# A change to a kernel

A Trainium2 kernel in raw Bass. Each change is traced through the code before it is run; then its result is given, and at the end why.

## The inputs

From the reference program:

~~~python
D_MODEL = 1024
BATCH = 1
SEQ = 128
DEPTH = 2
DEC_BATCH = 1
DEC_SEQ = 256
PAST_LEN = 128
GRID_W = 64
HEAD_DIM = 64
DIFF_HEADS = 4
GQA_HEADS = 8
GQA_KV_HEADS = 2
GQA_GROUP = GQA_HEADS // GQA_KV_HEADS
DIFF_WIDTH = DIFF_HEADS * 2 * HEAD_DIM
GQA_WIDTH = GQA_HEADS * HEAD_DIM
KV_WIDTH = GQA_KV_HEADS * HEAD_DIM
MIX_WIDTH = DIFF_WIDTH + GQA_WIDTH
IN_COLS = 3 * DIFF_WIDTH + GQA_WIDTH + 2 * KV_WIDTH
IN_SPLITS = (DIFF_WIDTH, 2 * DIFF_WIDTH, 3 * DIFF_WIDTH,
             3 * DIFF_WIDTH + GQA_WIDTH, 3 * DIFF_WIDTH + GQA_WIDTH + KV_WIDTH)
D_FF = 2816
N_EXPERTS = 8
TOP_K = 2
N_DENSE = (DEPTH + 1) // 2
N_MOE = DEPTH // 2
Q_BLOCK = 128
ROPE_THETA = 10000.0
EPS = 1e-6
DEEPNORM_ALPHA = (2 * DEPTH) ** 0.25
DEEPNORM_BETA = (8 * DEPTH) ** -0.25
kernel_name = "hybrid_diffusion_diffattn_gqa_moe_step"
~~~

The reference program's inputs, by name, type and shape:

~~~text
x_prompt: float32 [1, 128, 1024]
x_sample: float32 [1, 256, 1024]
cache_a_k: float32 [1, 2, 128, 4, 2, 64]
cache_a_v: float32 [1, 2, 128, 4, 128]
cache_b_k: float32 [1, 2, 128, 2, 64]
cache_b_v: float32 [1, 2, 128, 2, 64]
c: float32 [1, 1024]
c_ctx: float32 [1024]
w_ada: float32 [2, 1024, 6144]
b_ada: float32 [2, 6144]
w_in: float32 [2, 1024, 2304]
w_out: float32 [2, 1024, 1024]
diff_lambda: float32 [2, 4, 64]
diff_subln: float32 [2, 128]
qk_norm_gain: float32 [2, 2, 64]
ln_gain: float32 [2, 2, 1024]
ln_bias: float32 [2, 2, 1024]
w_ffn_gate: float32 [1, 1024, 2816]
w_ffn_up: float32 [1, 1024, 2816]
w_ffn_down: float32 [1, 2816, 1024]
w_router: float32 [1, 1024, 8]
w_moe_gate: float32 [1, 8, 1024, 2816]
w_moe_up: float32 [1, 8, 1024, 2816]
w_moe_down: float32 [1, 8, 2816, 1024]
~~~

## The kernel

This version passes the check below. Parts that the changes do not touch are left out, as marked.

~~~python
import math
from contextlib import ExitStack
import numpy as np
import concourse.bass as bass
from concourse import mybir
F32 = mybir.dt.float32
F32R = mybir.dt.float32r
I32 = mybir.dt.int32
ALU = mybir.AluOpType
ACT = mybir.ActivationFunctionType
AX = mybir.AxisListType.X
P = 128
# ... lines 13 to 15 left out
NT = 3
# ... lines 17 to 26 left out
NE = 8
# ... lines 28 to 67 left out
TABLE = 10
T_KIND, T_BASE, T_NEXT, T_ROW, T_EVEN, T_ODD = [TABLE * k for k in range(6)]
ROWS_MAX = 1248
STORES = 96
# ... lines 72 to 76 left out
def blocks_of(groups, tail, partner):
# ... lines 78 to 80 left out
    if partner:
        out.append((partner, P * groups + tail_tokens(tail), 2 * groups + (tail > 0), 1))
# ... lines 83 to 116 left out
SINGLES = [(0, 1, 0), (0, 2, 0), (1, 0, 0), (1, 1, 0), (1, 2, 0), (2, 0, 0), (2, 1, 0), (2, 2, 0), (3, 0, 0)]
VARIANTS = SINGLES + [(groups, tail, partner) for groups in (1, 2) for tail in range(3) for partner in (1, 2)]
# ... lines 119 to 156 left out
def build(nc, x_prompt, x_sample, cache_a_k, cache_a_v, cache_b_k, cache_b_v, c, c_ctx, w_ada,
# ... lines 158 to 161 left out
    with ctx:
# ... lines 163 to 226 left out
        ranks = sb("ranks", [P, 2, NE])
# ... lines 228 to 234 left out
        ahead_of = sb("ahead_of", [P, 2, NE])
        counted = sb("counted", [P, 4])
        alone = sb("alone", [P, 2, NE])
        table_f = sb("table_f", [P, 6, TABLE])
        sched = sb("sched", [P, 6 * TABLE], I32)
# ... lines 240 to 267 left out
        compared = small[:, 5 * NE * NE:7 * NE * NE].rearrange("p (n a e) -> p n a e", n=2, a=NE)
        in_turn = small[:, 7 * NE * NE:8 * NE * NE].rearrange("p (a e) -> p a e", a=NE)
        before = small[:, 8 * NE * NE:9 * NE * NE].rearrange("p (a e) -> p a e", a=NE)
# ... lines 271 to 362 left out
        rows_out = sem("rows_out")
# ... lines 364 to 430 left out
        def expert_loop(eng, at_top, run):
# ... lines 432 to 437 left out
            last = len(VARIANTS) - 1
            with nc.body(f"{name}_top", valid_engines=on):
                t = nc.snap(count, min_val=0, max_val=NE - 1)
                variant = eng.value_load(sched[0:1, bass.ds(t + T_KIND, 1)], min_val=0, max_val=last)
                def hint(lo, hi):
# ... lines 443 to 446 left out
                    with eng.If(variant < mid + 1):
                        hint(lo, mid)
                    with eng.If(variant > mid):
# ... lines 450 to 456 left out
            for k, (ng, tail, partner) in enumerate(VARIANTS):
                with nc.body(f"{name}_size{k}", valid_engines=on):
                    back = eng.mark_branch_hint_location()
                    top = NE - 2 if partner else NE - 1
                    run(nc.snap(count, min_val=0, max_val=top), ng, tail, partner)
                    nc.regs_alu(count, count, 2 if partner else 1, op=ALU.add)
# ... lines 463 to 468 left out
        def _(sp):
# ... lines 470 to 513 left out
            def experts_of(t):
                return [sp.value_load(sched[0:1, bass.ds(t + at, 1)], min_val=0, max_val=NE - 1)
# ... lines 516 to 527 left out
                then = experts_of(t + 1)
                for pos in range(RING):
                    freed(t, pos + GRANULES - RING)
                    load_granule(then, pos)
            now = experts_of(NE - 1)
            for pos in range(RING, GRANULES):
                freed(NE - 1, pos - RING)
                load_granule(now, pos)
            for i in range(NT):
                sp.wait_ge(out_ready[i], 1)
                dst = y_prompt[0] if i == 0 else y_sample[0][P * (i - 1):P * i, :]
                sp.dma_start(dst, x[:, i, :]).then_inc(y_stored, 16)
            sp.wait_ge(y_stored, 16 * NT)
        @block.gpsimd
        def _(pool):
            n_rstd = [0]
            def rstds(n, width):
                for _ in range(n):
                    n_rstd[0] += 1
                    pool.wait_ge(var_ready, n_rstd[0])
                    pool.tensor_tensor(rstd[:, 0:width], var_in[:, 0:width], neg_half[:, 0:width],
                                       ALU.pow).then_inc(rstd_ready, 1)
            def load_params(l):
                src = [(lam_in[:, :, :], diff_lambda[l].rearrange("a d -> (a d)").partition_broadcast(P)
                        .rearrange("p (a d) -> p a d", a=4)),
                       (subln[:, :], diff_subln[l].partition_broadcast(P)),
                       (qk_gain[:, :, :], qk_norm_gain[l].rearrange("a d -> (a d)").partition_broadcast(P)
                        .rearrange("p (a d) -> p a d", a=2)),
                       (cache_a[:, 0, :], cache_a_k[0, l].rearrange("t h c d -> t (h c d)")),
                       (cache_a[:, 1, :], cache_a_v[0, l].rearrange("t h d -> t (h d)")),
                       (cache_b[:, 0, :], cache_b_k[0, l].rearrange("t h d -> t (h d)")),
                       (cache_b[:, 1, :], cache_b_v[0, l].rearrange("t h d -> t (h d)"))]
                for dst, s in src:
                    pool.dma_start(dst, s).then_inc(params_loaded, 16)
            def load_ln(l, which):
                dst = ln_rows(2 * l + which)
                pool.dma_start(dst[0], ln_gain[l, which].partition_broadcast(P)).then_inc(ln_loaded, 16)
                pool.dma_start(dst[1], ln_bias[l, which].partition_broadcast(P)).then_inc(ln_loaded, 16)
            pool.memset(cond[:, :, :], 0.0).then_inc(pads_cleared, 1)
            pool.memset(bada[:, :], 0.0).then_inc(pads_cleared, 1)
            pool.dma_start(cond_raw[:, 0, :], c_ctx.rearrange("(p k) -> p k", k=KD)).then_inc(cond_loaded, 16)
            pool.dma_start(cond_raw[:, 1, :], c[0].rearrange("(p k) -> p k", k=KD)).then_inc(cond_loaded, 16)
            pool.wait_ge(pads_cleared, 2)
            pool.dma_start(bada[0:12, :], b_ada[0].rearrange("(j n) -> j n", n=512)).then_inc(bada_loaded, 16)
            pool.dma_start(cst[:, :], consts).then_inc(first_loaded, 16)
            pool.dma_start(x[:, 0, :], x_prompt[0]).then_inc(first_loaded, 16)
            pool.dma_start(x[:, 1:3, :], x_sample[0].rearrange("(i p) d -> p i d", p=P)).then_inc(first_loaded, 16)
            pool.dma_start(w_rt[:, :, :], w_router[0].rearrange("(k p) e -> p k e", p=P)).then_inc(router_loaded, 16)
            for l in range(DEPTH):
                if l == 0:
                    load_params(0)
                rstds(3, 8)
                rstds(3, 2)
                pool.wait_ge(post_done, 10 * l + 10)
                pool.wait_ge(qkv_copied, 15 * l + 15)
                pool.dma_start(new_a_k[0, l].rearrange("t h c d -> t (h c d)"), qkv[:, 0, AK:AV]).then_inc(stored, 16)
                pool.dma_start(new_a_v[0, l].rearrange("t h d -> t (h d)"), qkv[:, 0, AV:BQ]).then_inc(stored, 16)
                pool.dma_start(new_b_k[0, l].rearrange("t h d -> t (h d)"), qkv[:, 0, BK:BV]).then_inc(stored, 16)
                pool.dma_start(new_b_v[0, l].rearrange("t h d -> t (h d)"), qkv[:, 0, BV:COLS]).then_inc(stored, 16)
                rstds(3, 4)
                if l == 1:
                    for r0 in range(0, ROWS_MAX, P):
                        tall = min(P, ROWS_MAX - r0)
                        pool.dma_start(y_rows[r0:r0 + tall, :].rearrange("r (c f) -> r c f", f=P),
                                       cst[0:tall, C_ONES:C_ONES + P].unsqueeze(1).broadcast_to([tall, KD, P])
                                       ).then_inc(rows_cleared, 16)
                pool.wait_ge(oT_mm, 6 * l + 6)
                load_ln(l, 0)
                rstds(3, 1)
                pool.wait_ge(x_ready, 6 * l + 3)
                if l == 0:
                    pool.wait_ge(ada_mm, 12)
                    pool.dma_start(bada[0:12, :], b_ada[1].rearrange("(j n) -> j n", n=512)).then_inc(bada_loaded, 16)
                    pool.wait_ge(ada_expanded, 16)
                    load_ln(0, 1)
                    load_params(1)
                else:
                    pool.wait_ge(gather_mm, 16)
                if l == 0:
                    rstds(3, 1)
                else:
                    load_ln(1, 1)
            pool.wait_ge(rows_placed, 1)
            for when, dst, landed in ((0, early_rows, early_landed), (1, late_rows, late_landed)):
                pool.wait_ge(rows_out, STORES * (NE + when))
                for i in range(NT):
                    pool.indirect_dma_start(dst[:, i, :], None, y_rows[0:ROWS_MAX, :],
                                            bass.IndirectOffsetOnAxis(ap=row_at[:, when, i:i + 1], axis=0)
                                            ).then_inc(landed[i], 16)
            for i in range(NT):
                n_rstd[0] += 1
                pool.wait_ge(var_ready, n_rstd[0])
                pool.tensor_tensor(rstd[:, i:i + 1], var_in[:, i:i + 1], neg_half[:, i:i + 1],
                                   ALU.pow).then_inc(rstd_ready, 1)
                if i == 0:
                    pool.wait_ge(ln_loaded, 128)
                    pool.wait_ge(normed, 1)
                    pool.tensor_tensor(x[:, 0, :], x[:, 0, :], ln_par_end[0], ALU.mult).then_inc(gained_0, 1)
            pool.wait_ge(gained_0, 1)
            pool.tensor_tensor(x[:, 0, :], x[:, 0, :], ln_par_end[1], ALU.add).then_inc(out_ready[0], 1)
            pool.wait_ge(stored, 16 * 4 * DEPTH)
        @block.scalar
        def _(act):
            def copy_ada_row(l, j):
                a = 12 * l + j
                act.wait_ge(ada_mm, a + 1)
                if j >= 10:
                    dst = gate2_rows[:, j - 10, :]
                    if l:
                        act.wait_ge(ada_expanded, 16)
                else:
                    dst = ada_row[:, :]
                    if a:
                        act.wait_ge(ada_expanded, 16 * l + ada_expands_before(j))
                act.activation(dst, ps[:, piece_bank(l, j), :], ACT.Copy).then_inc(ada_row_copied, 1)
            def split_proj_weight(l, h):
                k, value, _, hi = proj_half(l, h)
                act.wait_ge(gu_landed[gu_slot[k]], gu_value[k])
                if h == PROJ_HALVES - 1:
                    act.wait_ge(s_mm, UNITS * (l + 1))
                elif h >= 3:
                    if (h - 3) % 2 == 0:
                        act.wait_ge(proj_half_used, 5 * l + (h - 3) // 2 + 1)
                    else:
                        act.wait_ge(qkv_mm, 15 * l + 3 * ((h - 3) // 2) + 3)
                elif l:
                    act.wait_ge(out_mm, 6 * l)
                act.activation(hi, value, ACT.Copy).then_inc(weight_hi, 1)
            def split_ffn_weight(q):
                ch, part = divmod(q, 3)
                value, _, hi = ffn_part(q)
                if part < 2:
                    k = dense_gu + ch
                    act.wait_ge(gu_landed[gu_slot[k]], gu_value[k])
                    if ch >= 2:
                        act.wait_ge(gu_mm, NT * (ch - 1))
                else:
                    act.wait_ge(d_landed[ch % D_SLOTS], 16 * (ch // D_SLOTS + 1))
                    if ch >= 2:
                        act.wait_ge(chunk_done, ch - 1)
                act.activation(hi, value, ACT.Copy).then_inc(weight_hi, 1)
            def copy_columns(j):
                act.wait_ge(ada_expanded, 16 + j + 1)
                act.activation(mod[:, j // 2, 4 * (j % 2):4 * (j % 2) + 4, :],
                               ps[:, piece_bank(1, j), 0:8].rearrange("p (k a) -> p k a", a=2), ACT.Identity,
                               bias=cst[:, C_ONES:C_ONES + 1] if j >= 2 else 0.0).then_inc(ada_exp_copied, 1)
            def modulate_tile(l, i):
                cd = min(i, 1)
                s, hi = (0, proj_in_hi) if l else (1, ffn_in_hi)
                act.wait_ge(x_turned, NT * l + i + 1)
                act.wait_ge(ada_exp_copied, 20 if l else 12)
                for kc in range(KD):
                    src = ps[:, 2 * i + kc // 4, P * (kc % 4):P * (kc % 4) + P]
                    ins = act.activation(hT[:, kc, P * i:P * i + P], src, ACT.Identity, bias=mod[:, 2 * s, kc, cd:cd + 1],
                                         scale=mod[:, 2 * s + 1, kc, cd:cd + 1])
                ins.then_inc(modulated, 1)
                act.wait_ge(modulated, NT * l + i + 1)
                act.activation(hi[:, :, P * i:P * i + P], hT[:, :, P * i:P * i + P], ACT.Copy).then_inc(input_hi, 1)
            def modulate(l, which):
                h = l
                hi = None if which else proj_in_hi
                for kc in range(KD):
                    if kc % 2:
                        if hi is not None:
                            act.wait_ge(hT_dve, 4 * h + kc // 2 + 1)
                            act.activation(hi[:, kc, :], hT[:, kc, :], ACT.Copy).then_inc(input_hi, 1)
# ... lines 694 to 856 left out
            act.wait_ge(sched_ready, 1).then_inc(rows_out, STORES)
            act.wait_ge(sched_ready, 1).then_inc(y_act, HELD)
            def expert(t, ng, tail, partner):
                turns = 2 if partner else 1
                s0 = t * STEPS + DENSE
                blocks = blocks_of(ng, tail, partner)
                steps = steps_of(blocks, partner > 0)
                _, ends = ends_of(steps, blocks)
                w = P * ng + tail_tokens(tail)
                if partner:
                    wp = tail_tokens(partner)
                    base1 = act.value_load(sched[0:1, bass.ds(t + (T_BASE + 1), 1)], min_val=0, max_val=SLOTS_PADDED - wp)
                if w > P:
                    base0 = act.value_load(sched[0:1, bass.ds(t + T_BASE, 1)], min_val=0, max_val=SLOTS_PADDED - w)
                if w > P or partner:
# ... lines 872 to 874 left out
                    if partner:
# ... lines 876 to 898 left out
                base2 = act.value_load(sched[0:1, bass.ds(t + T_NEXT, 1)], min_val=0, max_val=SLOTS_PADDED - P)
                act.activation(hT[:, :, 0:P], hT_all[:, :, bass.ds(base2, P)], ACT.Copy).then_inc(hTg_act, turns)
                rows = [act.value_load(sched[0:1, bass.ds(t + (T_ROW + role), 1)], min_val=0, max_val=ROWS_MAX)
                        for role in range(turns)]
                y0 = t * HELD + HELD * (turns - 1)
                act.wait_ge(rows_out, t * STORES + STORES)
# ... lines 905 to 920 left out
                left = STORES * turns
                for b, (kind, _, _, role) in enumerate(blocks):
# ... lines 923 to 925 left out
                    for c in range(P // tall):
                        act.dma_start(y_rows[bass.ds(row, tall), wide * c:wide * c + wide],
                                      y_sb[tall * c:tall * c + tall, b, wide * c:wide * c + wide]).then_inc(rows_out, 16)
                        left -= 16
                if left:
                    act.wait_ge(y_act, t * HELD + HELD * (turns + 1)).then_inc(rows_out, left)
# ... lines 932 to 937 left out
        def _(dve):
            chain = [0]
            n_rstd = [0]
            def link(ins):
                chain[0] += 1
                ins.then_inc(dve_step, 1)
                dve.wait_ge(dve_step, chain[0])
# ... lines 945 to 1227 left out
            for i in range(NT):
                other = logit[:, i, :].unsqueeze(1).broadcast_to([P, NE, NE])
                own = logit[:, i, :].unsqueeze(2).broadcast_to([P, NE, NE])
                dve.tensor_tensor(pr3[:, i], other, own, ALU.is_gt)
# ... lines 1232 to 1240 left out
            dve.tensor_scalar(chosen[:, :, :], place[:, :, :], 1.5, None, ALU.is_lt).then_inc(chosen_ready, 1)
# ... lines 1242 to 1249 left out
                k = HALF_ORDER[n]
                dve.wait_ge(hTok_hi, n + 1)
                dve.tensor_tensor(h_lo[:, k // 2, 512 * (k % 2):512 * (k % 2) + 512], ps[:, 1 + k, :],
                                  h_hi[:, k // 2, 512 * (k % 2):512 * (k % 2) + 512].bitcast(F32),
                                  ALU.subtract).then_inc(hTok_lo, 1)
            def gathered(m):
                dve.wait_ge(gather_mm, m + 1)
                dve.tensor_copy(hT_all[:, m % KD, HALF_SLOTS * (m // KD):HALF_SLOTS * (m // KD) + HALF_SLOTS],
                                ps[:, GATHER_BANKS[m % 4], 0:HALF_SLOTS]).then_inc(gather_dve, 1)
            for n in range(3):
                rows_rest(n)
            dve.wait_ge(prefix_mm, 1)
            levels = pairs[:, 0, 0:88].rearrange("p (e n) -> p e n", e=NE)
            link(dve.tensor_tensor(levels, ps[:, 0, 64:64 + NE].unsqueeze(2).broadcast_to([P, NE, 11]),
                                   cst[:, C_LEVEL:C_LEVEL + 11].unsqueeze(1).broadcast_to([P, NE, 11]), ALU.is_gt))
            link(dve.tensor_reduce(size[:, :], levels, AX, ALU.add))
            link(dve.tensor_scalar(size[:, :], size[:, :], 1.0, None, ALU.add))
            low3 = pairs[:, 1, 0:64].rearrange("p (e f) -> p e f", e=NE)
            link(dve.tensor_tensor(low3, size[:, :].unsqueeze(1).broadcast_to([P, NE, NE]),
                                   low.rearrange("p (e f) -> p e f", e=NE), ALU.mult))
            link(dve.tensor_reduce(base[:, :], low3, AX, ALU.add))
            link(dve.tensor_scalar(base[:, :], base[:, :], 32.0, None, ALU.mult))
            link(dve.scalar_tensor_tensor(out=slot_of[:, :, :], in0=ps[:, 0, 32:32 + NT * NE].rearrange("p (i e) -> p i e", i=NT),
                                          scalar=1.0, in1=base[:, :].unsqueeze(1).broadcast_to([P, NT, NE]),
                                          op0=ALU.add, op1=ALU.add))
            link(dve.tensor_tensor(slot_of[:, :, :], slot_of[:, :, :], chosen[:, :, :], ALU.mult))
            dve.tensor_reduce(where[:, :, 0:1].rearrange("p i a -> p (i a)"), slot_of[:, :, :], AX, ALU.add)
            link(dve.tensor_reduce(where[:, :, 1:2].rearrange("p i a -> p (i a)"), slot_of[:, :, :], AX, ALU.max))
            link(dve.tensor_tensor(where[:, :, 0:1], where[:, :, 0:1], where[:, :, 1:2], ALU.subtract))
            dve.tensor_scalar(where[:, :, 0:2], where[:, :, 0:2], -1.0, None, ALU.add).then_inc(where_ready, 1)
            dve.wait_ge(where_ready, 1)
            dve.wait_ge(hTok_mm, 6)
            for hf in range(2):
                iota = cst[:, C_IOTA:C_IOTA + HALF_SLOTS]
                if hf:
                    link(dve.tensor_scalar(where2[:, :, :], where[:, :, 0:2], -float(HALF_SLOTS), None, ALU.add))
                at = where2 if hf else where
                for i in range(NT):
                    ins = dve.tensor_scalar(pick_first[:, i, :], iota, at[:, i, 0:1], None, ALU.is_equal)
                link(ins)
                for i in range(NT):
                    ins = dve.scalar_tensor_tensor(out=pick[:, i, HALF_SLOTS * hf:HALF_SLOTS * hf + HALF_SLOTS], in0=iota,
                                                   scalar=at[:, i, 1:2], in1=pick_first[:, i, :],
                                                   op0=ALU.is_equal, op1=ALU.add)
                ins.then_inc(pick_ready, 1)
                dve.wait_ge(pick_ready, hf + 1)
                if hf == 0:
                    for n in range(3, 6):
                        rows_rest(n)
            gathered(1)
            gathered(3)
            some = cst[:, C_ORDER:C_ORDER + NE]
            order_of = cst[:, C_ORDER + NE:C_ORDER + 2 * NE]
            link(dve.tensor_scalar(groups[:, :], size[:, :], 2.5, None, ALU.is_gt))
            for g in range(2, 4):
                link(dve.scalar_tensor_tensor(out=groups[:, :], in0=size[:, :], scalar=4 * g - 1.5, in1=groups[:, :],
                                              op0=ALU.is_gt, op1=ALU.add))
            link(dve.scalar_tensor_tensor(out=size[:, :], in0=groups[:, :], scalar=-4.0, in1=size[:, :],
                                          op0=ALU.mult, op1=ALU.add))
            link(dve.tensor_scalar(size[:, :], size[:, :], 0.0, -1.0, ALU.max, ALU.add))
            link(dve.scalar_tensor_tensor(out=padded[:, :], in0=groups[:, :], scalar=4.0, in1=size[:, :],
                                          op0=ALU.mult, op1=ALU.add))
            link(dve.tensor_scalar(padded[:, :], padded[:, :], 32.0, 32.0, ALU.mult, ALU.add))
            link(dve.scalar_tensor_tensor(out=size[:, :], in0=groups[:, :], scalar=3.0, in1=size[:, :],
                                          op0=ALU.mult, op1=ALU.add))
            dve.tensor_copy(stacked[:, 0, :], base[:, :])
            dve.tensor_copy(stacked[:, 2, :], size[:, :])
            dve.tensor_copy(stacked[:, 3, :], order_of)
            dve.memset(ordered[:, :, :], 0.0)
            dve.memset(table_f[:, :, :], 0.0)
            dve.memset(hT_all[:, :, SLOTS:SLOTS_PADDED], 0.0).then_inc(slots_cleared, 1)
            gathered(5)
            large, little = wanted[:, 0, :], wanted[:, 1, :]
            dve.scalar_tensor_tensor(out=little, in0=size[:, :], scalar=1.5, in1=some, op0=ALU.is_lt, op1=ALU.mult)
            dve.scalar_tensor_tensor(out=ranks[:, 1, :], in0=size[:, :], scalar=-8.0, in1=order_of, op0=ALU.mult,
                                     op1=ALU.subtract)
            dve.scalar_tensor_tensor(out=ranks[:, 0, :], in0=size[:, :], scalar=8.0, in1=order_of, op0=ALU.mult,
                                     op1=ALU.subtract)
            link(dve.scalar_tensor_tensor(out=large, in0=size[:, :], scalar=1.5, in1=some, op0=ALU.is_gt, op1=ALU.mult))
            link(dve.scalar_tensor_tensor(out=large, in0=size[:, :], scalar=7.5, in1=large, op0=ALU.is_lt, op1=ALU.mult))
# ... lines 1330 to 1337 stand in the diff
            link(dve.tensor_reduce(ahead_of[:, :, :], compared, AX, ALU.add))
            gathered(7)
            rest, rest_turn = alone[:, 0, :], alone[:, 1, :]
# ... lines 1341 to 1364 stand in the diff
                                   rest_turn.unsqueeze(2).broadcast_to([P, NE, NE]), ALU.is_lt))
            link(dve.tensor_tensor(before, before, padded[:, :].unsqueeze(1).broadcast_to([P, NE, NE]), ALU.mult))
            link(dve.tensor_reduce(stacked[:, 1, :], before, AX, ALU.add))
            link(dve.tensor_tensor(turned, stacked[:, :, :].unsqueeze(2).broadcast_to([P, 5, NE, NE]),
                                   in_turn.unsqueeze(1).broadcast_to([P, 5, NE, NE]), ALU.mult))
            gathered(11)
            link(dve.tensor_reduce(ordered[:, :, 0:NE], turned, AX, ALU.add))
            base_t, row_t, kind_t, expert_t = [ordered[:, q, :] for q in range(4)]
            leads = ordered[:, 4, 0:NE]
            kind_f, base_f, next_f, rows_f, even_f, odd_f = [table_f[:, q, :] for q in range(6)]
            dve.tensor_tensor(kind_f[:, 0:NE], kind_t[:, 0:NE], kind_t[:, 1:NE + 1], ALU.add)
            dve.tensor_tensor(next_f[:, 0:NE], base_t[:, 2:NE + 2], base_t[:, 1:NE + 1], ALU.subtract)
            dve.tensor_tensor(odd_f[:, 0:NE], expert_t[:, 1:NE + 1], expert_t[:, 0:NE], ALU.subtract)
            dve.tensor_copy(base_f[:, 0:NE], base_t[:, 0:NE])
            dve.tensor_copy(even_f[:, 0:NE], expert_t[:, 0:NE])
            link(dve.tensor_copy(rows_f[:, 0:NE], row_t[:, 0:NE]))
            gathered(13)
            link(dve.scalar_tensor_tensor(out=kind_f[:, 0:NE], in0=kind_f[:, 0:NE], scalar=5.0, in1=leads,
                                          op0=ALU.add, op1=ALU.mult))
            dve.tensor_tensor(kind_f[:, 0:NE], kind_f[:, 0:NE], kind_t[:, 0:NE], ALU.add)
            dve.tensor_tensor(next_f[:, 0:NE], next_f[:, 0:NE], leads, ALU.mult)
            link(dve.tensor_tensor(alone[:, 0, :], odd_f[:, 0:NE], leads, ALU.mult))
            dve.tensor_tensor(next_f[:, 0:NE], next_f[:, 0:NE], base_t[:, 1:NE + 1], ALU.add)
            link(dve.tensor_tensor(odd_f[:, 0:NE], expert_t[:, 0:NE], alone[:, 0, :], ALU.add))
            link(dve.tensor_tensor(odd_f[:, 1:NE], odd_f[:, 1:NE], alone[:, 0, 0:NE - 1], ALU.subtract))
            dve.tensor_copy(sched[:, :], table_f[:, :, :].rearrange("p a n -> p (a n)")).then_inc(sched_ready, 1)
            gathered(15)
            link(dve.tensor_tensor(row_base[:, 0, :], stacked[:, 1, :], base[:, :], ALU.subtract))
            link(dve.tensor_tensor(row_of[:, :, :], slot_of[:, :, :],
                                   row_base[:, 0, :].unsqueeze(1).broadcast_to([P, NT, NE]), ALU.add))
            link(dve.tensor_tensor(row_of[:, :, :], row_of[:, :, :], chosen[:, :, :], ALU.mult))
            dve.tensor_reduce(row_f[:, 0, :], row_of[:, :, :], AX, ALU.add)
            link(dve.tensor_reduce(row_f[:, 1, :], row_of[:, :, :], AX, ALU.max))
            is_last = pairs[:, 0, 0:NT * NE].rearrange("p (i e) -> p i e", i=NT)
            dve.tensor_tensor(row_f[:, 0, :], row_f[:, 0, :], row_f[:, 1, :], ALU.subtract)
            link(dve.tensor_tensor(is_last, row_of[:, :, :], row_f[:, 1, :].unsqueeze(2).broadcast_to([P, NT, NE]),
                                   ALU.is_equal))
            link(dve.tensor_tensor(is_last, is_last, gates[:, :, :], ALU.mult))
            dve.tensor_reduce(row_gate[:, 1, :], is_last, AX, ALU.add)
            link(dve.tensor_tensor(gates[:, :, :], gates[:, :, :], is_last, ALU.subtract))
            dve.tensor_reduce(row_gate[:, 0, :], gates[:, :, :], AX, ALU.add)
            link(dve.tensor_scalar(row_f[:, :, :], row_f[:, :, :], -1.0, None, ALU.add))
            dve.tensor_copy(row_at[:, :, :], row_f[:, :, :]).then_inc(rows_placed, 1)
            dve.wait_ge(slots_cleared, 1)
            dve.wait_ge(gather_dve, 8)
            dve.wait_ge(gather_act, 8)
            dve.wait_ge(sched_ready, 1).then_inc(y_dve, HELD)
            dve.wait_ge(rows_placed, 1)
            def fold(i):
                dve.wait_ge(early_landed[i], 16)
                dve.scalar_tensor_tensor(out=early_rows[:, i, :], in0=early_rows[:, i, :], scalar=row_gate[:, 0, i:i + 1],
                                         in1=gate[:, min(i, 1), :], op0=ALU.mult, op1=ALU.mult).then_inc(folded, 1)
                dve.wait_ge(folded, 2 * i + 1)
                dve.scalar_tensor_tensor(out=x[:, i, :], in0=x[:, i, :], scalar=ALPHA, in1=early_rows[:, i, :],
                                         op0=ALU.mult, op1=ALU.add).then_inc(folded, 1)
            def expert(t, ng, tail, partner):
                turns = 2 if partner else 1
                s0 = t * STEPS + DENSE
                blocks = blocks_of(ng, tail, partner)
                steps = steps_of(blocks, partner > 0)
                _, ends = ends_of(steps, blocks)
                w = P * ng + tail_tokens(tail)
                if partner:
                    wp = tail_tokens(partner)
                    base1 = dve.value_load(sched[0:1, bass.ds(t + (T_BASE + 1), 1)], min_val=0, max_val=SLOTS_PADDED - wp)
                if w > P:
                    base0 = dve.value_load(sched[0:1, bass.ds(t + T_BASE, 1)], min_val=0, max_val=SLOTS_PADDED - w)
                if w > P or partner:
                    dve.wait_ge(gu_mm, s0)
                    if w > P:
                        ins = dve.tensor_copy(hT[:, 4:8, P:w], hT_all[:, 4:8, bass.ds(base0 + P, w - P)])
                    if partner:
                        ins = dve.tensor_copy(hT[:, 4:8, w:w + wp], hT_all[:, 4:8, bass.ds(base1, wp)])
                    ins.then_inc(hTg_rest_dve, turns)
                else:
                    dve.wait_ge(gu_mm, s0).then_inc(hTg_rest_dve, 1)
                for k, (_, _, sc, b, _) in enumerate(steps):
                    rows, f = step_shape(sc, blocks[b][0])
                    dve.wait_ge(sil_ready, s0 + (k + 1))
                    dve.tensor_tensor(hid_e[0:rows, k % 2, 0:f], hid_e[0:rows, k % 2, 0:f],
                                      ps[0:rows, 6 + k % 2, f:2 * f], ALU.mult).then_inc(
                                          hid_ready, 1 if k < len(steps) - 1 else 1 + turns * STEPS - len(steps))
                    if 3 <= k <= 5 and not partner:
                        with dve.If(t == NE - 1):
                            fold(k - 3)
                y0 = t * HELD + HELD * (turns - 1)
                dve.wait_ge(rows_out, t * STORES + STORES)
                for n, k in enumerate(sorted(ends)):
                    b = ends[k]
                    kind, _, bank, _ = blocks[b]
                    count = 1 if n < len(blocks) - 1 else turns * HELD - len(blocks) + 1
                    dve.wait_ge(y_mm, y0 + (n + 1))
                    if kind == 0:
                        ins = dve.tensor_copy(y_sb[:, b, 512:1024], ps[:, bank + 1, :])
                    elif kind == 2:
                        ins = dve.tensor_copy(y_sb[64:128, b, 512:1024], ps[64:128, bank, :])
                    else:
                        for c in range(2, 4):
# ... lines 1463 to 1468 stand in the diff
                link(dve.scalar_tensor_tensor(out=late_rows[:, i, :], in0=late_rows[:, i, :],
                                              scalar=row_gate[:, 1, i:i + 1], in1=gate[:, min(i, 1), :],
                                              op0=ALU.mult, op1=ALU.mult))
            def variance(i):
                link(dve.tensor_tensor(x[:, i, :], x[:, i, :], late_rows[:, i, :], ALU.add))
                for a in range(2):
                    ins = dve.bn_stats(stats[:, a, :], x[:, i, 512 * a:512 * a + 512])
                link(ins)
                link(dve.bn_aggr(mv_end[:, i, :], stats[:, :, :]))
                dve.tensor_scalar(var_in[:, i:i + 1], mv_end[:, i, 1:2], 1.0, EPS, ALU.mult, ALU.add).then_inc(var_ready, 1)
            def shift_of(i):
                n_rstd[0] += 1
                dve.wait_ge(rstd_ready, n_rstd[0])
                dve.scalar_tensor_tensor(out=shift[:, i:i + 1], in0=mv_end[:, i, 0:1], scalar=-1.0, in1=rstd[:, i:i + 1],
                                         op0=ALU.mult, op1=ALU.mult).then_inc(shift_ready, 1)
            def gain_and_bias(i):
                dve.wait_ge(normed, i + 1)
                link(dve.tensor_tensor(x[:, i, :], x[:, i, :], ln_par_end[0], ALU.mult))
                dve.tensor_tensor(x[:, i, :], x[:, i, :], ln_par_end[1], ALU.add).then_inc(out_ready[i], 1)
            dve.wait_ge(ln_loaded, 128)
            dve.wait_ge(folded, 2 * NT)
            last_rows(0)
            variance(0)
            last_rows(1)
            shift_of(0)
            variance(1)
            last_rows(2)
            shift_of(1)
            variance(2)
            gain_and_bias(1)
            shift_of(2)
            gain_and_bias(2)
        @block.tensor
        def _(pe):
            def ada_rows(l, j, k, chunks=range(KD)):
                a = 12 * l + j
                if chunks[0] == 0:
                    pe.wait_ge(gu_landed[gu_slot[k]], gu_value[k])
                    if l and j < 2:
                        pe.wait_ge(var_ready, 13)
                    elif l and j < 4:
                        pe.wait_ge(hidT_rest, DENSE)
                    elif a:
                        pe.wait_ge(ada_row_copied, a)
                        pe.wait_ge(ada_exp_copied, 16 * l + ada_expands_before(j))
                w = piece_view(k)
                for kc in chunks:
                    g = CT * (kc % 4)
                    pe.matmul(ps[g:g + CT, piece_bank(l, j), :], cond[:, kc, :], w[:, kc, :], start=(kc < 4),
                              stop=(kc >= 4 and kc < KD - 1))
                if chunks[-1] == KD - 1:
                    pe.matmul(ps[3 * CT:3 * CT + 2, piece_bank(l, j), :], cst[:, C_PIECE + 2 * j:C_PIECE + 2 * j + 2], bada[:, :],
                              start=False, stop=True).then_inc(ada_mm, 1)
            def ada_expand(l, k):
                if k < 4 or 8 <= k < 12:
                    j = k if k < 4 else k - 2
                    pe.wait_ge(ada_row_copied, 12 * l + j + 1)
                    for q in range(4):
                        ins = pe.matmul(ps[:, piece_bank(l, j), 2 * q:2 * q + 2], ada_row[:, P * q:P * q + P],
                                        cst[:, C_PART:C_PART + 2], start=True, stop=True)
                else:
                    half, cd = k % 4 // 2, k % 2
                    if k < 8:
                        pe.wait_ge(ada_row_copied, 12 * l + 4 + half + 1)
                        row = ada_row[:, :]
                    else:
                        pe.wait_ge(ada_row_copied, 12 * l + 12)
                        row = gate2_rows[:, half, :]
                    if k < 12 or l:
                        pe.wait_ge(ada_exp_copied, 16 * l + (k if k < 13 else k - 1))
                    ins = pe.matmul(ps[:, 7 if k < 12 else 6 + k % 2 if l else k % 4, :], cst[:, C_SEL + P * cd:C_SEL + P * cd + P], row,
                                    start=True, stop=True)
                ins.then_inc(ada_expanded, 1)
            def turn_x_tile(l, i):
                pe.wait_ge(x_ready, NT * l + i + 1)
                if l and i == 0:
                    pe.wait_ge(ada_exp_copied, 18)
                for kc in range(KD):
                    ins = pe.transpose(ps[:, 2 * i + kc // 4, P * (kc % 4):P * (kc % 4) + P], x[:, i, P * kc:P * kc + P], ident)
                ins.then_inc(x_turned, 1)
# ... lines 1549 to 1578 left out
            def project_half(l, h, banks, before, done):
# ... lines 1580 to 1584 left out
                for i in range(NT):
                    before(i)
# ... lines 1587 to 1835 left out
            def expert(t, ng, tail, partner):
                turns = 2 if partner else 1
                s0 = t * STEPS + DENSE
                blocks = blocks_of(ng, tail, partner)
                steps = steps_of(blocks, partner > 0)
# ... lines 1841 to 1897 left out
                def down_of(k):
# ... lines 1899 to 1930 left out
                    if sc == NSUPER - 1 and n_super < len(supers_of(partner > 0)) - 1 and ends_granule(k, 0):
                        ins.then_inc(y_mm, HELD)
                    if partner and k == max(ends):
                        ins.then_inc(y_mm, HELD)
                    elif k in ends and not partner:
                        ins.then_inc(y_mm, 1 if k < max(ends) else HELD - len(blocks) + 1)
                pe.wait_ge(hTg_act, t + 1)
                for k in range(len(steps) + 1):
                    if k == 1 and (ng * P + tail_tokens(tail) > P or partner):
# ... lines 1940 to 1977 left out
~~~

## The check

Each version is built for the chip and then run in the instruction-level simulator with its race detector on. The run must end, and the outputs must be finite and agree with the reference within bounds. A version can fail by a data race, a semaphore race, a deadlock, NaN or inf, wrong values, a read of memory that it has not written, or a refusal by the build. The simulator fills memory that was never written with NaN and refuses most reads of bytes that still belong to an earlier tile.

## Change 1, to the kernel above

~~~diff
--- before.py
+++ after.py
@@ -1330,8 +1330,7 @@
             dve.tensor_reduce(counted[:, 0:2], wanted[:, :, :], AX, ALU.add)
             link(dve.tensor_tensor(compared, ranks[:, :, :].unsqueeze(2).broadcast_to([P, 2, NE, NE]),
                                    ranks[:, :, :].unsqueeze(3).broadcast_to([P, 2, NE, NE]), ALU.is_gt))
-            dve.tensor_copy(before, compared[:, 1, :, :])
-            link(dve.tensor_scalar(counted[:, 0:1], counted[:, 0:1], -1.0, 0.0, ALU.add, ALU.max))
+            link(dve.tensor_copy(before, compared[:, 1, :, :]))
             link(dve.tensor_tensor(compared, compared, wanted[:, :, :].unsqueeze(2).broadcast_to([P, 2, NE, NE]),
                                    ALU.mult))
             dve.tensor_tensor(counted[:, 2:3], counted[:, 0:1], counted[:, 1:2], ALU.min)
@@ -1341,24 +1340,27 @@
             link(dve.scalar_tensor_tensor(out=wanted[:, :, :], in0=ahead_of[:, :, :], scalar=counted[:, 2:3],
                                           in1=wanted[:, :, :], op0=ALU.is_lt, op1=ALU.mult))
             dve.tensor_copy(stacked[:, 4, :], large)
-            dve.tensor_scalar(counted[:, 3:4], counted[:, 2:3], 2.5, None, ALU.is_lt)
             link(dve.tensor_tensor(rest, some, large, ALU.subtract))
+            dve.tensor_scalar(counted[:, 0:1], counted[:, 2:3], -2.0, 2.0, ALU.mult, ALU.add)
+            dve.tensor_scalar(counted[:, 3:4], counted[:, 2:3], 2.0, 1.0, ALU.mult, ALU.add)
             link(dve.tensor_tensor(rest, rest, little, ALU.subtract))
             link(dve.tensor_tensor(in_turn, rest.unsqueeze(1).broadcast_to([P, NE, NE]), before, ALU.mult))
-            link(dve.tensor_scalar(counted[:, 0:1], counted[:, 3:4], -8.0, 9.0, ALU.mult, ALU.add))
+            dve.tensor_scalar(counted[:, 0:1], counted[:, 0:1], 0.0, None, ALU.min)
             link(dve.tensor_reduce(rest_turn, in_turn, AX, ALU.add))
-            dve.tensor_scalar(ranks[:, 0, :], rest_turn, counted[:, 0:1], counted[:, 2:3], ALU.add, ALU.min)
-            dve.tensor_scalar(rest_turn, rest_turn, 1.0, None, ALU.add)
-            link(dve.tensor_scalar(counted[:, 3:4], counted[:, 3:4], 2.0, None, ALU.add))
+            dve.tensor_scalar(ranks[:, 0, :], rest_turn, 0.5, counted[:, 0:1], ALU.is_lt, ALU.mult)
+            dve.tensor_scalar(rest_turn, rest_turn, counted[:, 3:4], None, ALU.add)
+            link(dve.tensor_scalar(ranks[:, 1, :], ahead_of[:, 0, :], 0.5, 1.0, ALU.is_gt, ALU.add))
             gathered(9)
-            link(dve.scalar_tensor_tensor(out=rest_turn, in0=ranks[:, 0, :], scalar=2.0, in1=rest_turn, op0=ALU.mult,
-                                          op1=ALU.add))
-            dve.tensor_scalar(ahead_of[:, :, :], ahead_of[:, :, :], counted[:, 3:4], 1.0, ALU.mult, ALU.add)
+            link(dve.tensor_tensor(rest_turn, rest_turn, ranks[:, 0, :], ALU.add))
+            dve.scalar_tensor_tensor(out=ahead_of[:, 0, :], in0=ahead_of[:, 0, :], scalar=2.0, in1=ranks[:, 1, :],
+                                     op0=ALU.mult, op1=ALU.add)
+            dve.tensor_scalar(ranks[:, 0, :], ahead_of[:, 1, :], 0.5, 2.0, ALU.is_gt, ALU.add)
             link(dve.tensor_tensor(rest_turn, rest_turn, rest, ALU.mult))
+            link(dve.scalar_tensor_tensor(out=ahead_of[:, 1, :], in0=ahead_of[:, 1, :], scalar=2.0, in1=ranks[:, 0, :],
+                                          op0=ALU.mult, op1=ALU.add))
             link(dve.tensor_tensor(ahead_of[:, :, :], ahead_of[:, :, :], wanted[:, :, :], ALU.mult))
-            dve.tensor_tensor(little, little, ahead_of[:, 0, :], ALU.add)
             link(dve.tensor_tensor(rest_turn, rest_turn, ahead_of[:, 1, :], ALU.add))
-            link(dve.tensor_tensor(rest_turn, rest_turn, little, ALU.add))
+            link(dve.tensor_tensor(rest_turn, rest_turn, ahead_of[:, 0, :], ALU.add))
             dve.tensor_tensor(in_turn, rest_turn.unsqueeze(1).broadcast_to([P, NE, NE]),
                               order_of.unsqueeze(2).broadcast_to([P, NE, NE]), ALU.is_equal)
             link(dve.tensor_tensor(before, rest_turn.unsqueeze(1).broadcast_to([P, NE, NE]),
@@ -1463,6 +1465,10 @@
                             ins = dve.tensor_copy(y_sb[32 * c:32 * c + 32, b, 256 * c:256 * c + 256],
                                                   ps[32 * c:32 * c + 32, bank, 0:256])
                     ins.then_inc(y_dve, count)
+                if partner:
+                    with dve.If(t == NE - 2):
+                        for i in range(NT):
+                            fold(i)
             expert_loop(dve, lambda t, variant: None, expert)
             def last_rows(i):
                 dve.wait_ge(late_landed[i], 16)
~~~

### Trace

1. The diff, in order.
- Hunk 1: the copy of `compared[:, 1]` into `before` is now linked. The line that took one off `counted[:, 0:1]`, floored at 0, is gone.
- Hunk 2: the turn arithmetic for unpaired experts (`rest_turn`), large ones (`ahead_of[:, 0]`) and little ones (`ahead_of[:, 1]`) is rewritten, using `counted[:, 0:1]`, `counted[:, 3:4]`, `ranks[:, 0]` and `ranks[:, 1]`. The in-place addition to `little` is gone.
- Hunk 3: in the vector engine's `expert`, a partner body with `t == NE - 2` now calls `fold(0..2)` after its y copies. This touches `early_landed`, `folded`, `early_rows` and `x`.
No shape, pool or PSUM bank changes.

2. Hunk 1, ordering. `link` attaches an increment and waits for it, so anything the vector queue issued before a linked instruction is also finished. ScalarE/VectorE queues are strict FIFO in the Trainium skill's PSUM page. Its VectorE page warns that a same-engine read-after-write needs a semaphore or an intervening op. The reduce into `counted[:, 0:2]` is followed by linked `compared` and linked `before` instructions, and only then is it read by `min` into `counted[:, 2:3]`. That `min` is followed by the linked reduce into `ahead_of` before `scalar=counted[:, 2:3]` is used. The copy into `before` finishes before `compared` is multiplied in place. Ordered.

3. Hunk 2, first half. `counted[:, 0:1] = -2n+2` and `counted[:, 3:4] = 2n+1` read the closed `counted[:, 2:3]`. The next `link(... rest, rest, little ...)` closes both. `in_turn` is linked. The unlinked `min` with 0 reads a `counted[:, 0:1]` finished two links earlier. `link(dve.tensor_reduce(rest_turn...))` then closes it before it serves as a pointer scalar.

4. Second half. `ranks[:, 0]` and `rest_turn` are written without links, then `link(... ranks[:, 1] ...)` closes all three. Updating `rest_turn` in place after an earlier read is write-after-read, in the form the replaced lines also had. `rest_turn + ranks[:, 0]` reads closed data. `ahead_of[:, 0]` reads closed `ranks[:, 1]`. The new `ranks[:, 0]` follows the linked add that consumed the old one. `link(... rest_turn, rest ...)` closes both before `ahead_of[:, 1]` reads `ranks[:, 0]`. Each later add is linked. No read-after-write is left open.

5. Is `tensor_scalar(..., 0.5, counted[:, 0:1], is_lt, mult)` a legal mix? The skill's VectorE page lets each scalar operand be an fp32 immediate or a `[P, 1]` operand. Only two pointer scalars must share a dtype. The replaced code had the opposite mix, pointer then immediate. No objection is visible.

6. Old turn values. Large number k got `c3*k + 1`, little `c3*k + 2`, and rest r got `2*min(r + c0, n) + r + 1`. For n = 2 that is pairs (1,2), (4,5) and rest 3, 6, 7, 8. Turns run 1 to 8 in this coordinate.

7. New turn values.
- Large k: `2k + (k > 0) + 1` = 1, 4, 6, 8.
- Little k: `2k + (k > 0) + 2` = 2, 5, 7, 9.
- Rest r: `2n + 1 + r`, and for r = 0 plus `min(2 - 2n, 0)`, which gives 3 whenever n ≥ 1.
- n = 0: rest 1..8. n = 1: pair (1,2), rest 3, 4..8. n = 2: (1,2), (4,5), rest 3, 6, 7, 8. n = 3: (1,2), (4,5), (6,7), rest 3 and 6+1+1 = 8.
All four are permutations of 1..8. Both little and large masks come from `wanted`, so dropping the in-place `little` addition is made up by the constant 2.

8. What of n = 4? The removed line had `n = min(max(count0 - 1, 0), count1)`, and with eight experts that cannot exceed 3. Now `n = min(count0, count1)`, so four large and four little experts give n = 4 with no rest. The turns become 1, 2, 4, 5, 6, 7, 8, 9: turn 3 is empty and 9 matches no entry. That routing would lose an expert and corrupt the schedule. It needs four experts with at most 64 tokens and four of kinds 2..7. Total assignments are 3*128*2 = 768, so such a split is possible arithmetically. The inputs' router counts are not printed, so it cannot be shown to happen.

9. Variant numbers for newly paired experts. `kind_f = (k0 + k1 + 5)*lead + k0`, that is `2*k0 + k1 + 5` for a pair. With k0 in 2..7 and k1 in 0..1 this covers 9..20, and `VARIANTS` has 9 + 12 = 21 entries. In range.

10. Last iteration. For n ≤ 3, turn 8 belongs to a rest expert, so `t == NE - 1` runs a single and calls `fold(k - 3)` for k = 3..5. The last rest may now be a little expert, because every large one can be paired; previously a leftover large came last. Does a little variant have at least six steps? `steps_of` is left out. The body's `if 3 <= k <= 5 and not partner` is one form for every single variant, but the step count stays unproven by the printed lines. A shorter list would leave `dve.wait_ge(folded, 2 * NT)` unmet.

11. The added `If`. A pair at t = 6 occupies turns 7 and 8. From step 7, no n ≤ 3 produces that, so the branch is not taken and `folded` still receives 6 increments once. If it were taken, `fold` waits for `early_landed`, which needs `rows_out` at 96*8 = 768. Before the pair it is 96 + 6*96 = 672, and the pair adds 192 from the scalar queue, whose stores need only `y_dve` increments issued before the fold. No cycle. The early gather could overlap part of the pair's stores, but only in that unused case.

12. Order of bodies. Pair, single, pair, pair, single uses `count` steps 2, 1, 2, 2, 1 = 8. Pairs contribute `STORES * turns`, `HELD * (turns + 1)` targets and `hTg_act` by `turns`, all indexed from `t`. Pair after single and pair after pair both occurred under the old spacing of 3 and 2. Early rows are still safe: two distinct experts per token put the lower row outside the last turn. Row bases come from `padded` in turn order, so their total does not change.

13. Weighing. Every new read-after-write of the turn arithmetic is closed by a link, and the turns are valid for n = 0..3. The remaining dangers depend on data: n = 4 would give wrong values or a broken schedule, and a little last expert with few steps would hang. The riskiest new access is the second use of `ranks[:, 0, :]`, closed by `link(dve.tensor_tensor(rest_turn, rest_turn, rest, ALU.mult))`. The forecast is a pass, with reserve for the n = 4 routing.

Verdict before the run: it passes the check (chance of passing: 71 in 100).

### Result

The version failed with a semaphore race.

~~~text
SemaphoreRace: Pool (I-994) waits for semaphore $194 rows_out >= 768, which can be met by Activation (I-2065) (incremented it to 96), Activation (I-2503) (incremented it to 112), Activation (I-2508) (incremented it to 128), Activation (I-2509) (incremented it to 192), Activation (I-6831) (incremented it to 208), Activation (I-6838) (incremented it to 224), Activation (I-6845) (incremented it to 240), Activation (I-6850) (incremented it to 256), Activation (I-6855) (incremented it to 272), Activation (I-6860) (incremented it to 288), Activation (I-6865) (incremented it to 304), Activation (I-6870) (incremented it to 320), Activation (I-6875) (incremented it to 336), Activation (I-6880) (incremented it to 352), Activation (I-6881) (incremented it to 384), Activation (I-2503) (incremented it to 400), Activation (I-2508) (incremented it to 416), Activation (I-2509) (incremented it to 480), A
~~~

## Trying a fix

Pool I-994 is the early gather's wait, `STORES * (NE + when)` = 768. Activation raises `rows_out` to 96 at the start, 192 after a single, 384 after a pair, 480 after a single; the message is then cut. Likely two pairs follow, at turns 4 and 6: 672, then 864. Likely `some` leaves out expert 0, which takes turn 0, so n = 3 fills turns 1 to 7. The last pair crosses 768 with 16-count stores that no wait separates, so any six of them may satisfy Pool. Dropping the `-1.0` on `counted` allowed this pair. Early rows need 864 there, but 768 before a last single, whose `fold` precedes its stores. A signal from the vector body that knows which case runs supplies both and keeps the new pairing.

~~~diff
--- before.py
+++ after.py
@@ -362,4 +362,5 @@
         folded = sem("folded")
         rows_out = sem("rows_out")
+        early_stored = sem("early_stored")
         rows_cleared = sem("rows_cleared")
         rows_placed = sem("rows_placed")
@@ -610,5 +611,8 @@
             pool.wait_ge(rows_placed, 1)
             for when, dst, landed in ((0, early_rows, early_landed), (1, late_rows, late_landed)):
-                pool.wait_ge(rows_out, STORES * (NE + when))
+                if when:
+                    pool.wait_ge(rows_out, STORES * (NE + 1))
+                else:
+                    pool.wait_ge(early_stored, 1)
                 for i in range(NT):
                     pool.indirect_dma_start(dst[:, i, :], None, y_rows[0:ROWS_MAX, :],
@@ -1449,4 +1453,6 @@
                     if 3 <= k <= 5 and not partner:
                         with dve.If(t == NE - 1):
+                            if k == 3:
+                                dve.wait_ge(rows_out, STORES * NE).then_inc(early_stored, 1)
                             fold(k - 3)
                 y0 = t * HELD + HELD * (turns - 1)
@@ -1468,4 +1474,5 @@
                 if partner:
                     with dve.If(t == NE - 2):
+                        dve.wait_ge(rows_out, STORES * (NE + 1)).then_inc(early_stored, 1)
                         for i in range(NT):
                             fold(i)
~~~

A last single signals at 768, and its own stores follow Activation's wait for that same count. A last pair signals only at 864, the final total, after the vector's y copies, so nothing waits in a circle. Either path raises `early_stored` once before the first `fold`. Risks are one more semaphore, and a fault in left-out lines when a pair ends the schedule, such as a ring or step count that the first race hid. Chance of passing: 80 in 100.

The patched version passed the check.

The run bears out the path of a last pair, where the signal waits for 864: of the bodies, only a pair at turn 6 has 768 strictly inside its increments. The path of a last single, which waits for 768, was not taken with these inputs and rests on the printed code. No chip ran the patched version. The pairing stays, so this is a cure. The gather now also waits for the vector body, an overlap given up. "any six of them" is too high if the last pair has ten stores and a closing 32, like the pair in the message: the closing increment waits only for `y_act`, not for the stores, so four stores can then suffice. Expert 0 at turn 0 was a guess at left-out constants.

## Why change 1 failed

DMAs in flight that share a semaphore do not show at an intermediate count which of them has landed: the Trainium skill's DMA page. Before the change, the removed `-1.0` left a large expert over and the old turn values put a single last, so its stores followed Activation's own wait for 768. A chip could be harmed: the turn-6 expert's row can be a token's early row, gathered before its store lands.

The trace in hindsight. Step 11 held the right numbers (672, then 192 more) and even noted that the early gather could overlap the pair's stores, but dismissed it as "only in that unused case". It never tested 768 as an intermediate count. The added `with dve.If(t == NE - 2)` under `if partner` exists precisely for that case.

Steps 6 and 7 assumed eight experts at turns 1 to 8. `rest = some - large - little`, with `some` also multiplying both masks, was a sign that `some` likely excludes one expert; its values are in constants not printed. Step 10 rests on the same slip: with n = 3 the last turn is the second half of a pair, so no single body runs at `t == NE - 1`, and the three `fold` calls have to come from the pair's branch. Step 12's order "2, 1, 2, 2, 1" is contradicted by the message, which begins with a single, and its claim that early rows are safe ignored turn 6 inside a pair. Step 8's n = 4 needs eight pairable experts. With seven it cannot arise, and the patched version keeps that arithmetic and passes. Step 13 named only n = 4 and a short last single as remaining dangers, and so missed the last pair.

To carry over. When a change lets a group of increments span a wait threshold on a shared semaphore, compute the count before and after the group. It is a race if the threshold lies strictly inside and an increment the wait did not count could help meet it in place of a counted one and is ordered neither after the wait nor after the increments it counted. Treat a newly added guarded branch as a sign that its case may occur, and trace that case.
